# A change to a kernel

A Trainium2 kernel in raw Bass. Each change is traced through the code before it is run; then its result is given, and at the end why.

## The inputs

From the reference program:

~~~python
D_MODEL = 1024
BATCH = 1
SEQ = 512
DEPTH = 1
HEAD_DIM = 64
N_HEADS_TOTAL = D_MODEL // HEAD_DIM
A_HEADS = N_HEADS_TOTAL // 4
B_HEADS = 3 * N_HEADS_TOTAL // 8
C_HEADS = N_HEADS_TOTAL - A_HEADS - B_HEADS
C_KV_HEADS = 2
C_GROUP = C_HEADS // C_KV_HEADS
A_QK_DIM = HEAD_DIM // 2
A_V_DIM = HEAD_DIM
MOBA_BLOCK = 256
MOBA_TOPK = 3
MOBA_QCHUNK = 32
WINDOW = 128
DENSE_QBLOCK = 128
ALIBI_MAX = 8.0
A_Q_W = A_HEADS * 2 * A_QK_DIM
A_K_W = A_HEADS * 2 * A_QK_DIM
A_V_W = A_HEADS * A_V_DIM
B_W = B_HEADS * HEAD_DIM
C_Q_W = C_HEADS * HEAD_DIM
C_KV_W = C_KV_HEADS * HEAD_DIM
IN_WIDTH = A_Q_W + A_K_W + A_V_W + 3 * B_W + C_Q_W + 2 * C_KV_W
MIX_WIDTH = A_V_W + B_W + C_Q_W
PEER_HEADS = 8
PEER_NKEYS = 128
PEER_N = PEER_NKEYS * PEER_NKEYS
PEER_TOPK = 16
PEER_QDIM = 256
PEER_CHUNK = 128
N_MOD = 6
EPS = 1e-6
kernel_name = "hymba_diff_moba_swa_peer_adaln"
_drawn_inputs = setup_inputs
def setup_inputs(seed: int = 0) -> dict:
    key = jax.random.key(seed)
    ks = jax.random.split(key, 20)
    f32 = jnp.float32
    D = D_MODEL
    def nrm(k, shape, scale):
        return jax.random.normal(k, shape, f32) * scale
    return {
        "x": nrm(ks[0], (BATCH, SEQ, D), 1.0),
        "c": nrm(ks[1], (BATCH, D), 1.0),
        "norm1_g": 1.0 + nrm(ks[2], (DEPTH, D), 0.02),
        "norm2_g": 1.0 + nrm(ks[3], (DEPTH, D), 0.02),
        "w_ada": nrm(ks[4], (DEPTH, D, N_MOD * D), 0.5 * D ** -0.5),
        "b_ada": nrm(ks[5], (DEPTH, N_MOD * D), 0.02),
        "w_in": nrm(ks[6], (DEPTH, D, IN_WIDTH), D ** -0.5),
        "w_out": nrm(ks[7], (DEPTH, MIX_WIDTH, D), MIX_WIDTH ** -0.5),
        "lam_q1": nrm(ks[8], (DEPTH, A_QK_DIM), 0.1),
        "lam_k1": nrm(ks[9], (DEPTH, A_QK_DIM), 0.1),
        "lam_q2": nrm(ks[10], (DEPTH, A_QK_DIM), 0.1),
        "lam_k2": nrm(ks[11], (DEPTH, A_QK_DIM), 0.1),
        "subln_g": 1.0 + nrm(ks[12], (DEPTH, A_V_DIM), 0.02),
        "sinks": nrm(ks[13], (DEPTH, C_HEADS), 0.5),
        "peer_wq": nrm(ks[14], (DEPTH, D, PEER_HEADS * PEER_QDIM), D ** -0.5),
        "peer_keys": nrm(ks[15], (DEPTH, PEER_HEADS, 2, PEER_NKEYS, PEER_QDIM // 2), (PEER_QDIM // 2) ** -0.5),
        "peer_u": nrm(ks[16], (DEPTH, PEER_N, D), D ** -0.5),
        "peer_v": nrm(ks[17], (DEPTH, PEER_N, D), (PEER_HEADS * PEER_TOPK) ** -0.5),
        "final_g": 1.0 + nrm(ks[18], (D,), 0.02),
    }
def setup_inputs(seed=0):
    import zlib
    import numpy as np
    out = dict(_drawn_inputs(seed))
    spreads = {}
    factors = {'norm1_g': 8.0,
     'norm2_g': 8.0,
     'b_ada': 3.997,
     'lam_q1': 64.0,
     'lam_k1': 64.0,
     'lam_q2': 6.187,
     'lam_k2': 8.0,
     'subln_g': 8.0,
     'sinks': 64.0,
     'peer_wq': 3.691,
     'peer_keys': 3.719,
     'peer_u': 4.102,
     'peer_v': 3.717,
     'final_g': 8.142}
    for name, (base, spread) in spreads.items():
        noise = np.random.default_rng([zlib.crc32(name.encode()), seed]).standard_normal(out[name].shape)
        drawn = base * np.exp(spread * noise) if base else spread * noise
        out[name] = __import__('jax').numpy.asarray(drawn.astype(out[name].dtype))
    for name, factor in factors.items():
        out[name] = (out[name] * factor).astype(out[name].dtype)
    return out
~~~

## The kernel

This version passes the check below. Parts that the changes do not touch are left out, as marked.

~~~python
import numpy as np
import concourse.bass as bass
from concourse import mybir
from contextlib import ExitStack
P = 128
D, S = 1024, 512
KD = D // P
NT = S // P
HD = 64
NA, NB, NCH = 4, 6, 6
CG = NCH // 2
NHEADS = NA + NB + NCH
# ... lines 13 to 16 left out
GT = 1
DT = S - GT * P
GB = 32
# ... lines 20 to 47 left out
Q_TILES = [0, 1, 4, 5, 6, 10, 11, 12]
# ... lines 49 to 76 left out
def peer_block_kernel(nc, x, c_col, norm1_col, w_ada, b_ada, w_in, w_out, lam_vecs, subln_row, sinks_row,
# ... lines 78 to 81 left out
    with ctx:
# ... lines 83 to 88 left out
        def at(name, kib, shape, dt=f32):
            return nc.alloc_sbuf_tensor_at(name, shape, dt, offset=base + int(kib * 1024))
        x_sb = at("x_sb", 0, [P, NT, D])
        square = at("square", 16, [P, NT, D])
        h1_hi = at("h1_hi", 16, [P, KD, S], f32r)
        h1 = at("h1", 32, [P, KD, S])
        h1_lo = at("h1_lo", 32, [P, KD, S], f32r)
# ... lines 96 to 99 left out
        oT_lo = [at(f"oT_lo{j}", kib, [P, KD // 2, P], f32r) for j, kib in enumerate((188, 198))]
        Sb = at("Sb", 84, [P, 6, S])
# ... lines 102 to 104 left out
        qkT = at("qkT", 112, [P, QK_TILES, S])
# ... lines 106 to 109 left out
        g2_row = at("g2_row", 172, [P, D])
        mod_acc = at("mod_acc", 176, [P, 2, 512])
        sh_acc = at("sh_acc", 184, [P, D])
        o_tile = [at(f"o_tile{i}", kib, [P, D]) for i, kib in enumerate((140, 144, 180, 184))]
        o_sq = at("o_sq", 188, [P, NA * HD])
# ... lines 115 to 121 stand in the diff
        oT_last = at("oT_last", 180, [P, KD, P], f32r)
        oT_last_lo = at("oT_last_lo", 140, [P, KD, P], f32r)
        h2 = at("h2", 16, [P, NT, D])
        hT = at("hT", 24, [P, KD, P])
        keys = at("keys", 140, [P, 2 * PH, NKEYS])
# ... lines 127 to 134 stand in the diff
        topp = at("topp", 194, [P, NT, PH, TOPK], u32)
        side_u = at("side_u", 104, [P, 2, NT * PH * TOPK], u32)
        eidx = at("eidx", 197, [P, PH * TOPK], u32)
        gate = at("gate", 198, [P, NT, PH * TOPK])
        onehot = at("onehot", 48, [P, TOPK, PH * TOPK], bf16)
        iota_a = at("iota_a", 52, [P, TOPK, PH * TOPK], bf16)
        si16 = at("si16", 156, [P, NT, 2, TOPK, PH], bf16)
        side16 = at("side16", 158, [P, 2, NT, TOPK, PH], bf16)
        a_act = at("a_act", 20, [P, AHEAD, DT])
        y0 = at("y0", 32, [P, D])
        g_in = [at(f"g_in{j}", kib, [P, DT // GB, 4, GB]) for j, kib in enumerate((56, 182))]
        cols = at("cols", 56, [P, 3, DT])
        v_raw = [at(f"v_raw{j}", kib, [P, D]) for j, kib in enumerate((48, 52, 164, 190))]
        u_raw = at("u_raw", 96, [P, 2, D])
        u_hi = [at(f"u_hi{j}", kib, [P, D], f32r) for j, kib in enumerate((88, 80))]
        u_lo = [at(f"u_lo{j}", kib, [P, D], f32r) for j, kib in enumerate((92, 64))]
        v_hi = at("v_hi", 112, [P, 2, D], f32r)
        v_lo = at("v_lo", 120, [P, 2, D], f32r)
        g_out = [at("g_out0", 112, [P, P, GB]), at("g_out1", 140, [P, P, GB])]
        hot_j = at("hot_j", 128, [P, 2, 4, P])
        hot_i = at("hot_i", 132, [P, 2, 4, P])
        w_hi = [at(f"w_hi{j}", kib, [P, 2, DT], f32r) for j, kib in enumerate((128, 194))]
        w_lo = [at(f"w_lo{j}", kib, [P, 2, DT], f32r) for j, kib in enumerate((176, 179))]
        rows = [at(f"row{j}", k, [P, D]) for j, k in enumerate((84, 104, 108, 136, 160, 168,
# ... lines 159 to 161 left out
        w_hi_end = at("w_hi_end", 156, [P, TAIL, DT], f32r)
        w_lo_end = at("w_lo_end", 132, [P, TAIL, DT], f32r)
# ... lines 164 to 166 left out
        dist = sb("dist", [P, S])
# ... lines 168 to 201 left out
        wgt = sb("wgt", [P, 4])
# ... lines 203 to 223 left out
        s_wohi, s_wolo, s_othi = sem("w_out_hi_ready"), sem("w_out_lo_ready"), sem("o_hi_ready")
# ... lines 225 to 229 left out
        s_dv = sem("vector_steps")
# ... lines 231 to 242 left out
        s_hhi, s_hT = sem("h_hi_ready"), sem("hT_ready")
        s_u, s_v = [sem("u_loaded0"), sem("u_loaded1")], [sem(f"v_loaded{j}") for j in range(4)]
        s_uhi, s_ulo, s_vhi, s_vlo = sem("u_hi_ready"), sem("u_lo_ready"), sem("v_hi_ready"), sem("v_lo_ready")
# ... lines 246 to 251 left out
        s_x2, s_f2, s_fm, s_fs, s_res = (sem(n) for n in ("x2_ready", "x2_squares", "x2_mean", "x2_std", "result_ready"))
        gates = nc.dram_tensor("gates", [DT // GB, P, NCHUNK, GB], f32).ap()
        spill = nc.dram_tensor("spill", [SPILL, P, DT], f32).ap()
        y_bank = [[bank["S0"], bank["S1"]], [bank["S2"], bank["T0"]], [bank["T1"], bank["G"]]]
        def at_end(m):
            return isinstance(m, int) and m >= NCHUNK - TAIL
        def after(eng, s, n):
            if isinstance(n, int) and n < 1:
# ... lines 260 to 266 stand in the diff
            return pair.rearrange("p i (b t) -> p i b t", t=GB)
        def weight_pair(w, w_end, i, c):
            if at_end(i):
# ... lines 270 to 272 left out
        def within(i, last=NCHUNK - 1):
# ... lines 274 to 315 left out
        def done(eng, ins, s):
            tally[s.name] = tally.get(s.name, 0) + 1
            ins.then_inc(s, 1)
            eng.wait_ge(s, tally[s.name])
# ... lines 320 to 338 left out
        SUB_NORM_AT = [LAST[7] + n for n in (6, 10, 16, 17)]
        H2_SLOT = [0, 1, 1, 3]
# ... lines 341 to 348 stand in the diff
            if e < 4:
                eng.wait_ge(s_qfront, e - 1)
# ... lines 351 to 355 left out
        for J, (i, j) in enumerate(JOBS):
            for qt, kk, _, _ in plan[j][1]:
                for n in (TILES.index(qt), TILES.index(kk)):
                    if n not in known:
                        NEEDS[J] = NEEDS.get(J, []) + [n]
                        known.add(n)
            v = {"C": 3, "A": 7, "B": 12}[plan[j][0]]
            if v not in known:
                VALUES[J] = [v]
                known.add(v)
        block = ctx.enter_context(nc.Block())
        @block.tensor
        def _(pe):
# ... lines 369 to 401 left out
            def columns(s, acc):
# ... lines 403 to 411 left out
            columns(1, sh_acc).then_inc(full["G"], 1)
# ... lines 413 to 416 left out
            def first_two():
                banks = [bank["G"], bank["S0"]]
                for j in range(KD + 2):
                    for n in range(2):
# ... lines 421 to 429 left out
                        if 0 <= k < KD:
                            pe.wait_ge(s_h1hi, k + 1)
                            kk = slice(k * P, k * P + P)
# ... lines 433 to 444 left out
            def project(n, part):
# ... lines 446 to 450 left out
                for k in range(2 * part, 2 * part + 2):
                    kk = slice(k * P, k * P + P)
# ... lines 453 to 457 left out
            def project_v(n, part):
# ... lines 459 to 466 left out
                hi = w_in_hi[:, pair, :].rearrange("p a (k c) -> p a k c", k=KD)
                lo = w_in_lo[:, pair, :].rearrange("p a (k c) -> p a k c", k=KD)
# ... lines 469 to 510 left out
            def pv(J):
# ... lines 512 to 522 left out
                place = HD + n * HD if ahead else n * HD
# ... lines 524 to 589 left out
            for J in range(-2, N + 1):
# ... lines 591 to 634 left out
                if J == N - 2:
                    for b, tiles in EARLY_O:
                        o_columns_last(b, tiles)
# ... lines 638 to 652 left out
            def key_scores(e):
# ... lines 654 to 658 left out
                    if e % 4 == 3:
                        mm.then_inc(full[kb[i]], 1)
# ... lines 661 to 675 stand in the diff
                    emptied(("h2T", i, half))
            for e in range(2):
                take(f"S{e}", ("q", e))
                q_passes(e, slice(0, NT - 1)).then_inc(s_qfront, 1)
            for half in range(2):
                h2_columns(NT - 1, half, f"T{(N + 1 + half) % 2}")
            for e in range(2):
                b = f"S{e}"
                for k in range(KD):
                    pe.wait_ge(s_hT, k // 4 + 1)
                    mm = pe.matmul(bank[b][:, (NT - 1) * P:S], wq_raw[:, e, k * P:k * P + P], hT[:, k, :],
# ... lines 687 to 692 left out
            for e in range(2, 2 * PH):
                b = f"S{e % 3}"
                take(b, ("q", e))
                q_passes(e, slice(0, NT)).then_inc(full[b], 1)
                key_scores(e - 1)
            key_scores(2 * PH - 1)
            def a_chunk(i, c, part=range(KD)):
# ... lines 700 to 702 left out
                ps = bank[f"S{c % 2}" if early else f"O{c % 2}"]
                if part[0] == 0:
                    after(pe, s_gelu, i - 1)
                    pe.wait_ge(s_uhi, i + 1)
                    pe.wait_ge(s_ulo, i + 1)
# ... lines 708 to 716 stand in the diff
                a_chunk(i, i)
            for tile in range(NT - GT):
# ... lines 719 to 722 left out
                for n, m in enumerate((key_f[:, tile + GT, 0, :], key_f[:, tile + GT, 1, :], gate[:, tile + GT, :])):
# ... lines 724 to 730 left out
                for tb in range(4 * tile, 4 * tile + 4):
                    for b in range(GB // 4):
                        B = tb * (GB // 4) + b
# ... lines 734 to 742 left out
                for i in BETWEEN[tile + 1][:-1] if tile < NT - GT - 1 else BETWEEN[NT - GT]:
                    a_chunk(i, i)
            a_chunk(EARLY, 0)
            emptied(("cols", NT - GT - 1))
            pe.wait_ge(s_gt, DT // 4)
            pe.wait_ge(s_gelu, EARLY)
            def v_chunk(i, c):
# ... lines 750 to 753 left out
                for t in range(NT - GT):
                    tt = slice(t * P, t * P + P)
# ... lines 756 to 823 left out
        def _(sp):
# ... lines 825 to 843 left out
            for n, (s, first, last) in enumerate(ADA_PIECES):
                if n == 2:
                    sp.dma_start(x_sb[:, :, :], x[0].rearrange("(t p) d -> p t d", p=P)).then_inc(s_x, 16)
# ... lines 847 to 875 left out
            def load_w_out(k, s):
                sp.dma_start(w_outs[k][:, :], w_out[k * P:k * P + P, :]).then_inc(s, 16)
# ... lines 878 to 881 left out
            sp.dma_start(x_sb[:, :, :], x[0].rearrange("(t p) d -> p t d", p=P)).then_inc(s_x, 16)
# ... lines 883 to 950 left out
            for n in range(NT + 1):
# ... lines 952 to 954 left out
                sp.dma_start(out[0, i * P:i * P + P, part], x_sb[:, i, part]).then_inc(s_out, 16)
            sp.wait_ge(s_out, 16 * (NT + 1))
        @block.gpsimd
        def _(pool):
# ... lines 959 to 972 left out
            pool.affine_select(out=dist[:, :], in_=dist[:, :], compare_op=ALU.is_ge, fill=FAR, base=S - P,
                               pattern=[[-1, S]], channel_multiplier=1).then_inc(s_const, 1)
# ... lines 975 to 989 left out
            for i in range(NT):
                pool.wait_ge(s_ms, 2 + i)
                r = slice(NT + i, NT + i + 1)
                pool.tensor_tensor(rstd[:, r], ss[:, r], power[:, 0:1], ALU.pow).then_inc(s_std, 1)
            def wq_low(e):
                pool.wait_ge(s_qhi, e + 1)
                wq_place_free(pool, e)
                pool.tensor_tensor(wq_lo[e % 2][:, :], wq_raw[:, e % 4, :], wq_hi_of(e)[:, :].bitcast(f32),
# ... lines 998 to 1002 left out
            def split_u(i, c):
                if not within(i):
                    return
                if i == 1:
                    taken(pool, ("q", 2 * PH - 1))
                pool.wait_ge(s_uhi, i + 1)
                pool.tensor_tensor(u_lo[c % 2][:, :], u_raw[:, c % 2, :], u_hi[c % 2][:, :].bitcast(f32),
                                   ALU.subtract).then_inc(s_ulo, 1)
            def gather(n, c):
                if not within(n):
                    return
                place = place_of(n, c)
# ... lines 1015 to 1019 left out
                pool.tensor_copy(stage[:, place:place + 1], eidx[:, bass.ds(n, 1)]).then_inc(s_stg, 1)
                pool.wait_ge(s_stg, n + 1)
                pool.sem_inc(s_clear, 1)
                for table, slot in ((peer_u, 2 * place), (peer_v, 2 * place + 1)):
                    pool.indirect_dma_start(rows[slot][:, :], None, table[:, :],
                                            bass.IndirectOffsetOnAxis(stage[:, place:place + 1], 0))\
# ... lines 1026 to 1039 left out
        def _(act):
# ... lines 1041 to 1051 left out
            for i in range(NT):
                act.activation(square[:, i, :], x_sb[:, i, :], ACT.Square, accum_out=ss[:, i:i + 1]).then_inc(s_ss, 1)
# ... lines 1054 to 1056 left out
            for i in range(NT):
                act.activation(x_sb[:, i, :], x_sb[:, i, :], ACT.Identity, scale=rstd[:, i:i + 1]).then_inc(s_xn, 1)
            def win_high(n):
# ... lines 1060 to 1062 left out
                act.activation(w_in_hi[:, n % 3, :], w_raw[:, n % 3, :], ACT.Copy).then_inc(s_inhi, 1)
# ... lines 1064 to 1108 left out
            def take_pT(J):
# ... lines 1110 to 1113 left out
                act.activation(pT[:, J % 2, 0:n], ps[:, 0:n], ACT.Copy).then_inc(freeing(("pT", J)), 1)
            def take_oT(i):
                if i >= 1:
                    taken(act, ("y", i - 1, 1))
                for half in range(2):
                    ps = taken(act, ("oT", i, half))
                    act.activation(oT[:, 4 * half:4 * half + 4, :], ps[:, :].rearrange("p (a b) -> p a b", b=P),
                                   ACT.Copy).then_inc(s_othi, 1)
            def take_oT_first(tiles):
                key = ("oT_first", tiles[0])
                ps = taken(act, key)
                act.activation(oT[:, tiles[0]:tiles[-1] + 1, :],
                               ps[:, 0:len(tiles) * P].rearrange("p (a b) -> p a b", b=P), ACT.Copy)\
                   .then_inc(s_othi, 1)
            def take_oT_last(b, tiles):
                ps = taken(act, ("oT_last", b))
                act.activation(oT_last[:, tiles[0]:tiles[-1] + 1, :],
                               ps[:, 0:len(tiles) * P].rearrange("p (a b) -> p a b", b=P), ACT.Copy)\
                   .then_inc(s_othi, 1)
            def out_high(k):
# ... lines 1134 to 1137 left out
                    act.wait_ge(s_wout, 16 * 5)
                    unit_done(act, 19)
# ... lines 1140 to 1152 stand in the diff
                act.wait_ge(s_wq[e % 4], 16 * (e // 4 + 1))
                act.activation(wq_hi_of(e)[:, :], wq_raw[:, e % 4, :], ACT.Copy).then_inc(s_qhi, 1)
            for J in range(-1, N):
# ... lines 1156 to 1180 left out
                if J == TILE_END[0] + 3:
                    for tiles in AB_TILES:
                        take_oT_first(tiles)
# ... lines 1184 to 1204 left out
            def take_scores(g, i):
# ... lines 1206 to 1209 left out
                act.activation(sc[:, n % 8, :], ps[:, :], ACT.Copy).then_inc(freeing(("sc", g, i)), 1)
            def u_high(i, c):
# ... lines 1212 to 1215 left out
                act.activation(u_hi[c % 2][:, :], u_raw[:, c % 2, :], ACT.Copy).then_inc(s_uhi, 1)
            for e in range(2 * PH):
# ... lines 1218 to 1224 left out
                act.activation(qT[:, e % 3, :], ps[:, :], ACT.Copy).then_inc(freeing(("q", e)), 1)
# ... lines 1226 to 1243 left out
            def w_high(i, c):
# ... lines 1245 to 1251 left out
                act.activation(weight_pair(w_hi, w_hi_end, i, c), gate_pair(c), ACT.Copy).then_inc(s_whi, 1)
            def gelu(i, slot, c):
# ... lines 1254 to 1257 left out
                act.activation(a_act[:, bass.ds(slot, 1), :].rearrange("p o t -> p (o t)"),
                               bank[f"S{c % 2}" if early else f"O{c % 2}"][:, 0:DT], ACT.Gelu).then_inc(s_gelu, 1)
# ... lines 1260 to 1282 left out
            for tile in range(NT - GT):
                for tb in range(4 * tile, 4 * tile + 4):
                    i = beside(tb)
                    after(act, s_gst[tb % 2], 16 * (tb // 2))
                    for b in range(GB // 4):
                        act.wait_ge(s_gm, tb * (GB // 4) + b + 1)
# ... lines 1289 to 1294 left out
                    act.wait_ge(s_gt, (tb + 1) * (GB // 4))
# ... lines 1296 to 1324 left out
            def squares(i, half=None):
                part = slice(0, D) if half is None else slice(512 * half, 512 * half + 512)
                to = ss[:, 2 * NT + i:2 * NT + i + 1] if half is None else half_ss[:, 2 * i + half:2 * i + half + 1]
                act.activation(rows[2][:, part], x_sb[:, i, part], ACT.Square, accum_out=to).then_inc(s_f2, 1)
# ... lines 1329 to 1332 left out
            def parts_and_tile(m, c, late, numbers):
                parts(m, c, late, numbers)
                if isinstance(m, int) and m == NCHUNK - AHEAD - 4:
                    act.wait_ge(s_x2, 1)
# ... lines 1337 to 1340 left out
            for i in range(GT, NT):
                for half in range(2):
                    act.wait_ge(s_x2, 2 * i + half)
# ... lines 1344 to 1347 left out
        def _(dve):
            def bcast(ap, shape):
                return ap.to_broadcast(shape)
            for _, maps, scale, slope, _, _, _, _ in plan:
                half = slice(maps[0][2], maps[0][2] + HD)
                place = Q_TILES.index(maps[0][0])
# ... lines 1354 to 1358 left out
            dve.tensor_tensor(c_silu[:, :], c_in[:, :], c_tmp[:, :], ALU.mult).then_inc(s_silu, 1)
# ... lines 1360 to 1379 left out
            def mod_row(n):
# ... lines 1381 to 1389 left out
                ins.then_inc(freeing(("row", n)), 1)
# ... lines 1391 to 1414 left out
            dve.tensor_scalar(ss[:, 0:NT], ss[:, 0:NT], 1.0 / D, EPS, ALU.mult, ALU.add).then_inc(s_ms, 1)
# ... lines 1416 to 1427 left out
            dve.scalar_tensor_tensor(out=a1_col[:, :], in0=m_cols[:, 0:KD], scalar=1.0, in1=n1_col[:, :],
                                     op0=ALU.add, op1=ALU.mult).then_inc(freeing("mod_cols"), 1)
            win_low(2)
            emptied(dve, "mod_cols")
            for k in range(KD):
                ps = bank[turn[("xT", k)][0]]
                dve.wait_ge(s_h1hi, k + 1)
                if k % 2 == 0:
                    dve.tensor_scalar(h1[:, k, :], ps[:, :], a1_col[:, k:k + 1], sh1_col[:, k:k + 1],
                                      ALU.mult, ALU.add).then_inc(freeing(("xT", k)), 1)
# ... lines 1438 to 1442 left out
            dve.tensor_reduce(lam_s[:, 0:2], lam_prod[:, :, :], AX, ALU.add).then_inc(s_lp, 1)
# ... lines 1444 to 1475 left out
            def combine(J):
# ... lines 1477 to 1487 left out
                dve.scalar_tensor_tensor(out=one, in0=two, scalar=r, in1=one,
                                         op0=ALU.mult, op1=ALU.add).then_inc(s_comb, 1)
# ... lines 1490 to 1495 left out
            def group_out(g):
# ... lines 1497 to 1502 left out
                if kind == "C":
                    dve.wait_ge(s_es, i + 1)
                    done(dve, dve.tensor_tensor(sums, sums, esink[:, i * NCH:i * NCH + NCH], ALU.add), s_dv)
# ... lines 1506 to 1509 left out
                dve.tensor_tensor(o, ps[:, HD:HD + nh * HD].rearrange("p (h d) -> p h d", d=HD),
                                  r.unsqueeze(2).to_broadcast([P, nh, HD]), ALU.mult).then_inc(freeing(("o", g)), 1)
                if kind == "A":
                    emptied(dve, ("o", g))
                    sq = o_sq[:, :].rearrange("p (h d) -> p h d", d=HD)
                    done(dve, dve.tensor_tensor(sq, o, o, ALU.mult), s_dv)
                    done(dve, dve.tensor_reduce(sso[:, i * NA:i * NA + NA], sq, AX, ALU.add), s_dv)
            def sub_norm(i):
                o = o_tile[i][:, 0:NA * HD].rearrange("p (h d) -> p h d", d=HD)
                done(dve, dve.tensor_tensor(o, o, sso[:, i * NA:i * NA + NA].unsqueeze(2).to_broadcast([P, NA, HD]),
                                            ALU.mult), s_dv)
                done(dve, dve.tensor_tensor(o, o, subln[:, :].unsqueeze(1).to_broadcast([P, NA, HD]), ALU.mult), s_dv)
            def add_mixer(i, half):
                if i == 0:
                    dve.wait_ge(s_x, 32)
                at = slice(512 * half, 512 * half + 512)
                ps = taken(dve, ("y", i, half))
                dve.tensor_tensor(mod_acc[:, half, :], ps[:, :], g1_row[:, at], ALU.mult)\
                   .then_inc(freeing(("y", i, half)), 1)
                emptied(dve, ("y", i, half))
                ins = dve.tensor_tensor(x_sb[:, i, at], x_sb[:, i, at], mod_acc[:, half, :], ALU.add)
                done(dve, ins, s_x1 if half else s_dv)
            def norm_in(i):
                r = slice(NT + i, NT + i + 1)
                done(dve, dve.tensor_tensor_reduce(out=flat, in0=x_sb[:, i, :], in1=x_sb[:, i, :], scale=1.0,
                                                   scalar=0.0, op0=ALU.mult, op1=ALU.add, accum_out=ss[:, r]), s_dv)
                dve.tensor_scalar(ss[:, r], ss[:, r], 1.0 / D, EPS, ALU.mult, ALU.add).then_inc(s_ms, 1)
            def norm_out(i):
                r = slice(NT + i, NT + i + 1)
                dve.wait_ge(s_std, 2 + i)
                done(dve, dve.scalar_tensor_tensor(out=h2[:, H2_SLOT[i], :], in0=x_sb[:, i, :], scalar=rstd[:, r],
                                                   in1=a2_row[:, :], op0=ALU.mult, op1=ALU.mult), s_dv)
                own = h2[:, H2_SLOT[i], :]
                dve.tensor_tensor(own, own, sh2_row[:, :], ALU.add).then_inc(s_h2, 1)
# ... lines 1544 to 1557 stand in the diff
                dve.wait_ge(s_othi, O_KEYS.index(key) + 1)
                dve.tensor_tensor(lo, ps[:, 0:lo.shape[1] * P].rearrange("p (a b) -> p a b", b=P), hi.bitcast(f32),
                                  ALU.subtract).then_inc(freeing(key), 1)
            def o_low_last(b, tiles):
                part = slice(tiles[0], tiles[-1] + 1)
                o_low(("oT_last", b), oT_last[:, part, :], oT_last_lo[:, part, :])
            def wq_low(e, J):
                dve.wait_ge(s_qhi, e + 1)
                taken(dve, ("pT", J))
                dve.tensor_tensor(wq_lo[e][:, :], wq_raw[:, e, :], wq_hi_of(e)[:, :].bitcast(f32), ALU.subtract)\
                   .then_inc(s_qlo, 1)
            for J in range(-2, N):
# ... lines 1570 to 1587 left out
                if J == N - 1:
                    for b, tiles in EARLY_O:
                        o_low_last(b, tiles)
# ... lines 1591 to 1598 left out
                if J == LAST[7] + 2:
                    dve.tensor_scalar(sso[:, :], sso[:, :], 1.0 / HD, EPS, ALU.mult, ALU.add).then_inc(s_sso, 1)
# ... lines 1601 to 1682 left out
            def decode_all():
# ... lines 1684 to 1688 left out
                place, other = mod_acc[:, 0, :], mod_acc[:, 1, :]
# ... lines 1690 to 1693 left out
                done(dve, dve.tensor_copy(place, pos), s_dv)
                split_u(FIRST_LOW)
                done(dve, dve.tensor_scalar(one, one, -1.0, 0.0, ALU.add, ALU.max), s_dv)
                done(dve, dve.scalar_tensor_tensor(out=one, in0=two, scalar=-6.0, in1=one, op0=ALU.add, op1=ALU.max),
                     s_dv)
                done(dve, dve.scalar_tensor_tensor(out=one, in0=place, scalar=-48.0, in1=one, op0=ALU.add,
                                                   op1=ALU.max), s_dv)
                done(dve, dve.tensor_scalar(two, one, 8.0, 8.0, ALU.mult, ALU.add), s_dv)
                done(dve, dve.tensor_scalar(other, one, 4.0, 24.0, ALU.mult, ALU.add), s_dv)
                split_u(FIRST_LOW + 1)
                done(dve, dve.scalar_tensor_tensor(out=two, in0=one, scalar=16.0, in1=two, op0=ALU.mult, op1=ALU.min),
                     s_dv)
                done(dve, dve.scalar_tensor_tensor(out=other, in0=one, scalar=48.0, in1=other, op0=ALU.add,
# ... lines 1707 to 1711 left out
                done(dve, dve.tensor_tensor(side16[:, 1, :, :, :].rearrange("p t k h -> p t h k"),
                                            place.rearrange("p (t h k) -> p t h k", t=NT, h=PH),
                                            two.rearrange("p (t h k) -> p t h k", t=NT, h=PH), ALU.subtract), s_dv)
                dve.wait_ge(s_si, NT)
            def normalise():
                every = gate[:, :, :].rearrange("p t (h k) -> p (t h) k", k=TOPK)
                dve.wait_ge(s_ge, 1)
                done(dve, dve.tensor_reduce(gsum[:, :], every, AX, ALU.add), s_dv)
                done(dve, dve.reciprocal(gsum[:, :], gsum[:, :]), s_dv)
                done(dve, dve.tensor_tensor(every, every, gsum[:, :].unsqueeze(2).to_broadcast([P, NT * PH, TOPK]),
                                            ALU.mult), s_idx)
            def split_u(i):
                if i == FIRST_LOW:
                    dve.wait_ge(s_ulo, i)
                if i >= FIRST_LOW:
                    dve.wait_ge(s_uhi, i + 1)
                    dve.tensor_tensor(u_lo[i % 2][:, :], u_raw[:, i % 2, :], u_hi[i % 2][:, :].bitcast(f32),
                                      ALU.subtract).then_inc(s_ulo, 1)
            def decode(i, ready, chunks):
                for s in range(2):
                    done(dve, dve.tensor_tensor(onehot[:, :, :], side16[:, s, i, :, :].rearrange("p k h -> p (k h)")
                                                .unsqueeze(1).to_broadcast([P, TOPK, HK]), iota_a[:, :, :],
# ... lines 1734 to 1737 left out
                    done(dve, dve.tensor_tensor(hot, hot, si16[:, i, s, :, :].unsqueeze(2)
                                                .to_broadcast([P, TOPK, TOPK, PH]), ALU.mult), s_dv)
                    for n in chunks[s][1]:
                        split_u(n)
                    for half in (8, 4, 2):
                        done(dve, dve.tensor_tensor(onehot[:, 0:half, :], onehot[:, 0:half, :],
                                                    onehot[:, half:2 * half, :], ALU.add), s_dv)
                    hot = onehot[:, :, :].rearrange("p a (k h) -> p a k h", h=PH)
                    ins = dve.tensor_tensor(key_f[:, i, s, :].rearrange("p (h k) -> p k h", h=PH), hot[:, 0, :, :],
                                            hot[:, 1, :, :], ALU.add)
                    done(dve, ins, s_dv if s == 0 or i < GT else ready)
                    for n in chunks[s][2]:
                        split_u(n)
                if i < GT:
                    done(dve, dve.scalar_tensor_tensor(out=eidx[:, :], in0=key_f[:, i, 0, :], scalar=float(NKEYS),
                                                       in1=key_f[:, i, 1, :], op0=ALU.mult, op1=ALU.add), ready)
            decode_all()
            for tile in range(NT - GT):
                if tile == 0:
                    first, last = FIRST_LOW + 3, BETWEEN[0].stop
                    decode(GT, s_dv, [([first], [], [first + 1]), ([], [first + 2], [])])
                    normalise()
                    rest = list(range(first + 3, last))
                else:
                    rest = list(BETWEEN[tile])[1:]
                    decode(tile + GT, s_idx, [([], rest[0:1], rest[1:2]), ([], rest[2:3], rest[3:4])])
                    rest = rest[4:]
                if tile == NT - GT - 1:
# ... lines 1766 to 1773 left out
                for B in range(tile * P // 4, (tile + 1) * P // 4):
                    after(dve, s_gm, B - 1)
                    for tok in range(4):
                        n = 4 * B + tok
                        dve.tensor_scalar(hot_i[:, B % 2, tok, :], iota_k[:, :], cols[:, 0, n:n + 1],
                                          cols[:, 2, n:n + 1], ALU.is_equal, ALU.mult)
                    dve.tensor_tensor(hot_j[:, B % 2, :, :], iota_k[:, :].unsqueeze(1).to_broadcast([P, 4, P]),
                                      cols[:, 1, 4 * B:4 * B + 4].unsqueeze(2).to_broadcast([P, 4, P]),
                                      ALU.is_equal).then_inc(s_hot, 1)
                    if B % 4 == 3:
                        split_u(BETWEEN[tile].stop + B // 4 - 8 * tile + 1)
            for i in list(BETWEEN[3][1:]) + [EARLY]:
                split_u(i)
            done(dve, dve.memset(y0[:, :], 0.0), s_dv)
            dve.wait_ge(s_gm, DT // 4)
            def product(i, c):
                if not within(i):
                    return
                late = isinstance(i, int) and i >= MAIN
                dve.wait_ge(s_g[c // 4 % 2], 16 * (over(i, c, 8) + 1))
# ... lines 1794 to 1798 left out
                dve.tensor_tensor(gate_pair(c), by_block(a_act[:, slot:slot + 2, :]), gate_pair(c), ALU.mult)\
# ... lines 1800 to 1806 left out
            def row_sum(n, c):
                q = slice(c % 4, c % 4 + 1)
                dve.wait_ge(s_wgt, n + 1)
                after(dve, s_acc, n)
                place = place_of(n, c)
                dve.wait_ge(s_got[2 * place + 1], 16 * (over(n, c, RING) + 1))
                dve.scalar_tensor_tensor(out=y0[:, :], in0=rows[2 * place + 1][:, :], scalar=wgt[:, q], in1=y0[:, :],
                                         op0=ALU.mult, op1=ALU.add).then_inc(s_acc, 1)
            def split_v(i, c):
                end = at_end(i)
                hi, lo = (v_hi_end, v_lo_end) if end else (v_hi, v_lo)
                q = i % TAIL if end else c % 2
                dve.wait_ge(s_vhi, i + 1)
                if end:
                    dve.wait_ge(s_a, NCHUNK)
                dve.tensor_tensor(lo[:, q, :], v_raw[c % 4][:, :], hi[:, q, :].bitcast(f32), ALU.subtract)\
                   .then_inc(s_vlo, 1)
            def chunk(i, c, late, numbers):
# ... lines 1825 to 1831 left out
                for n, g in numbers:
                    after(dve, s_dot, n)
                    place = place_of(n, g)
                    dve.wait_ge(s_got[2 * place], 16 * (over(n, g, RING) + 1))
                    dve.scalar_tensor_tensor(out=rows[2 * place][:, :], in0=rows[2 * place][:, :], scalar=1.0,
                                             in1=h2[:, 0, :],
                                             op0=ALU.mult, op1=ALU.mult, accum_out=dots[:, g % 4:g % 4 + 1])\
# ... lines 1839 to 1841 left out
                for n, g in sums:
                    row_sum(n, g)
                if not late and within(i + NEXT):
                    q = (c + 1) % 2
                    dve.wait_ge(s_uhi, i + NEXT + 1)
                    dve.tensor_tensor(u_lo[q][:, :], u_raw[:, q, :], u_hi[q][:, :].bitcast(f32),
                                      ALU.subtract).then_inc(s_ulo, 1)
            last_y = rows[1][:, 0:512], rows[1][:, 512:1024]
            def mean_squares(i):
                r = slice(2 * NT + i, 2 * NT + i + 1)
                if i < GT:
                    dve.wait_ge(s_f2, 1)
                    dve.tensor_scalar(ss[:, r], ss[:, r], 1.0 / D, EPS, ALU.mult, ALU.add).then_inc(s_fm, 1)
                    return
                dve.wait_ge(s_f2, 1 + 2 * i)
                done(dve, dve.tensor_tensor(ss[:, r], half_ss[:, 2 * i:2 * i + 1], half_ss[:, 2 * i + 1:2 * i + 2],
                                            ALU.add), s_dv)
                dve.tensor_scalar(ss[:, r], ss[:, r], 1.0 / D, EPS, ALU.mult, ALU.add).then_inc(s_fm, 1)
            def last_norm(i):
                r = slice(2 * NT + i, 2 * NT + i + 1)
# ... lines 1862 to 1864 left out
                for part in (slice(0, 512), slice(512, D)) if i == NT - 1 else (slice(0, D),):
                    dve.scalar_tensor_tensor(out=x_sb[:, i, part], in0=x_sb[:, i, part], scalar=rstd[:, r],
                                             in1=fin_row[:, part], op0=ALU.mult, op1=ALU.mult).then_inc(s_res, 1)
            def chunk_and_tile(m, c, late, numbers):
                chunk(m, c, late, numbers)
                if not isinstance(m, int):
                    return
                if m == NCHUNK - 2 * AHEAD + 1:
                    dve.wait_ge(s_acc, PH * TOPK)
                    done(dve, dve.tensor_tensor(y0[:, :], y0[:, :], g2_row[:, :], ALU.mult), s_dv)
                if m == NCHUNK - 2 * AHEAD + 2:
                    dve.tensor_tensor(x_sb[:, 0, :], x_sb[:, 0, :], y0[:, :], ALU.add).then_inc(s_x2, 1)
                if m == NCHUNK - AHEAD - 2:
                    mean_squares(0)
                if m == NCHUNK - AHEAD:
                    last_norm(0)
            dve.wait_ge(s_gst[0], 16 * (BLOCKS // 2))
# ... lines 1882 to 1885 left out
            def last_half(i, half):
                part = slice(512 * half, 512 * half + 512)
                dve.wait_ge(s_yt, 2 * (i - GT) + half + 1)
                done(dve, dve.tensor_tensor(last_y[half], y_bank[i - GT][half][:, :], g2_row[:, part],
                                            ALU.mult), s_dv)
                ins = dve.tensor_tensor(x_sb[:, i, part], x_sb[:, i, part], last_y[half], ALU.add)
                ins.then_inc(s_x2, 1)
            last_half(GT, 0)
            last_half(GT, 1)
            for i in range(GT, NT):
# ... lines 1896 to 1931 left out
~~~

## The check

Each version is built for the chip and then run in the instruction-level simulator with its race detector on. The run must end, and the outputs must be finite and agree with the reference within bounds. A version can fail by a data race, a semaphore race, a deadlock, NaN or inf, wrong values, a read of memory that it has not written, or a refusal by the build. The simulator fills memory that was never written with NaN and refuses most reads of bytes that still belong to an earlier tile. The race detector takes semaphore waits and drains, with what follows from them, as order. Queue order serves between TensorE's matmuls and transposes, except in the row-tile case below; on another engine it does not order a compute instruction's write after an earlier compute instruction's read, whatever the distance. It also counts as data races, when nothing orders them, two engines on one PSUM bank and 32-partition quadrant, reads included; two matmuls from different row tiles of one tiling mode into one bank and quadrant; and two Pool instructions in which different Q7 cores both read or both write the same 16 partitions, the cores being counted from each operand's start partition. A wait on an engine's compute instruction covers its earlier compute instructions. Most reads of SBUF or PSUM bytes last written under another tensor's name are refused, padding included.

## Change 1, to the kernel above

~~~diff
--- before.py
+++ after.py
@@ -115,7 +115,7 @@
         pT = at("pT", 190, [P, 2, S])
         b_half = at("b_half", 194, [P, 3, 512])
         w_outs = [at(f"w_outs{k}", kib, [P, D]) for k, kib in enumerate((48, 52, 56, 60, 112, 116, 132, 136))]
-        wo_hi = [at(f"wo_hi{k}", kib, [P, D], f32r) for k, kib in enumerate((24, 28, 44, 76))]
+        wo_hi = [at(f"wo_hi{k}", kib, [P, D], f32r) for k, kib in enumerate((24, 28))]
         wo_hi_c = [at(f"wo_hi{k}", kib, [P, D], f32r) for k, kib in ((5, 194), (6, 104), (7, 108))]
         wo_lo = [at(f"wo_lo{k}", kib, [P, D], f32r) for k, kib in enumerate((48, 52, 56, 60, 112, 116, 132, 136))]
         v_r = at("v_r", 156, [P, NT, V_COLS], f32r)
@@ -127,8 +127,8 @@
         wq_raw = at("wq_raw", 96, [P, 4, D])
         wq_hi = [at(f"wq_hi{j}", kib, [P, D], f32r) for j, kib in enumerate((88, 80))]
         wq_lo = [at(f"wq_lo{j}", kib, [P, D], f32r) for j, kib in enumerate((92, 84))]
-        h_hi = at("h_hi", 32, [P, S // GB, KD, GB], f32r)
-        h_lo = at("h_lo", 64, [P, S // GB, KD, GB], f32r)
+        h_hi = at("h_hi", 32, [P, KD, S], f32r)
+        h_lo = at("h_lo", 64, [P, KD, S], f32r)
         sc = at("sc", 112, [P, 8, S])
         qT = at("qT", 128, [P, 3, S])
         si = at("si", 190, [P, NT, PH, 2, TOPK], u32)
@@ -260,7 +260,7 @@
                 return
             eng.wait_ge(s, n)
         def half_columns(h, i, half):
-            return h[:, i * P // GB:i * P // GB + P // GB, 4 * half:4 * half + 4, :].rearrange("p n a t -> p a n t")
+            return h[:, 4 * half:4 * half + 4, i * P:i * P + P]
         def gate_pair(c):
             return g_in[c // 4 % 2][:, :, c % 4:c % 4 + 2, :].rearrange("p b i t -> p i b t")
         def by_block(pair):
@@ -341,8 +341,14 @@
         def out_hi(k, half=None):
             if k == 4:
                 return v_r[:, :, 192:448] if half is None else v_r[:, 2 * half:2 * half + 2, 192:448]
+            if k in (2, 3):
+                last = (h_hi, h_lo)[k - 2][:, :, (NT - 1) * P:S]
+                return last if half is None else last[:, 4 * half:4 * half + 4, :]
             t = wo_hi[k] if k < 4 else wo_hi_c[k - 5]
             return t[:, :] if half is None else t[:, half * 512:half * 512 + 512]
+        def in_pieces(k, whole):
+            pieces = {2: KD, 3: KD, 4: NT}
+            return whole.rearrange("p (t c) -> p t c", t=pieces[k]) if k in pieces else whole
         def wq_hi_of(e):
             return wq_hi[e % 2]
         def wq_place_free(eng, e):
@@ -661,15 +667,15 @@
                 if e % 4 != 3:
                     mm.then_inc(s_qTu, 1)
             def q_passes(e, tiles):
-                blocks = slice(tiles.start * P // GB, tiles.stop * P // GB)
+                columns = slice(tiles.start * P, tiles.stop * P)
                 ps = bank[f"S{e % 3}"][:, tiles.start * P:tiles.stop * P]
                 pe.wait_ge(s_qhi, e + 1)
                 pe.wait_ge(s_qlo, e + 1)
                 for k in range(KD):
                     kk = slice(k * P, k * P + P)
-                    pe.matmul(ps, wq_hi_of(e)[:, kk], h_hi[:, blocks, k, :], start=(k == 0), stop=False)
-                    pe.matmul(ps, wq_hi_of(e)[:, kk], h_lo[:, blocks, k, :], start=False, stop=False)
-                    mm = pe.matmul(ps, wq_lo[e % 2][:, kk], h_hi[:, blocks, k, :], start=False, stop=(k == KD - 1))
+                    pe.matmul(ps, wq_hi_of(e)[:, kk], h_hi[:, k, columns], start=(k == 0), stop=False)
+                    pe.matmul(ps, wq_hi_of(e)[:, kk], h_lo[:, k, columns], start=False, stop=False)
+                    mm = pe.matmul(ps, wq_lo[e % 2][:, kk], h_hi[:, k, columns], start=False, stop=(k == KD - 1))
                 return mm
             for i in range(NT - 1):
                 for half in range(2):
@@ -708,9 +714,9 @@
                 q = c % 2
                 for k in part:
                     kk = slice(k * P, k * P + P)
-                    pe.matmul(ps[:, 0:DT], u_hi[q][:, kk], h_hi[:, GT * P // GB:S // GB, k, :], start=(k == 0), stop=False)
-                    pe.matmul(ps[:, 0:DT], u_hi[q][:, kk], h_lo[:, GT * P // GB:S // GB, k, :], start=False, stop=False)
-                    mm = pe.matmul(ps[:, 0:DT], u_lo[q][:, kk], h_hi[:, GT * P // GB:S // GB, k, :], start=False, stop=(k == KD - 1))
+                    pe.matmul(ps[:, 0:DT], u_hi[q][:, kk], h_hi[:, k, GT * P:S], start=(k == 0), stop=False)
+                    pe.matmul(ps[:, 0:DT], u_hi[q][:, kk], h_lo[:, k, GT * P:S], start=False, stop=False)
+                    mm = pe.matmul(ps[:, 0:DT], u_lo[q][:, kk], h_hi[:, k, GT * P:S], start=False, stop=(k == KD - 1))
                 if part[-1] == KD - 1:
                     mm.then_inc(s_a, 1)
             for i in BETWEEN[0][:-1]:
@@ -1140,13 +1146,12 @@
                 if k == 4:
                     taken(act, ("o", 2 * NT - 1))
                 raw = w_outs[k][:, :]
-                act.activation(out_hi(k), raw.rearrange("p (t c) -> p t c", t=NT) if k == 4 else raw, ACT.Copy)\
-                   .then_inc(s_wohi, 1)
+                act.activation(out_hi(k), in_pieces(k, raw), ACT.Copy).then_inc(s_wohi, 1)
             def take_h2T(i, half):
                 ps = taken(act, ("h2T", i, half))[:, :].rearrange("p (a b) -> p a b", b=P)
                 if i == NT - 1:
                     act.activation(hT[:, 4 * half:4 * half + 4, :], ps, ACT.Copy).then_inc(s_hT, 1)
-                act.activation(half_columns(h_hi, i, half), ps.rearrange("p a (n t) -> p a n t", t=GB), ACT.Copy)                   .then_inc(s_hhi, 1)
+                act.activation(half_columns(h_hi, i, half), ps, ACT.Copy).then_inc(s_hhi, 1)
             def wq_high(e):
                 if e >= 2:
                     wq_place_free(act, e)
@@ -1544,14 +1549,12 @@
             def h_low(i, half):
                 ps = taken(dve, ("h2T", i, half))
                 dve.wait_ge(s_hhi, 2 * i + half + 1)
-                dve.tensor_tensor(half_columns(h_lo, i, half), ps[:, :].rearrange("p (a n t) -> p a n t", a=4, t=GB),
+                dve.tensor_tensor(half_columns(h_lo, i, half), ps[:, :].rearrange("p (a b) -> p a b", b=P),
                                   half_columns(h_hi, i, half).bitcast(f32), ALU.subtract)\
                    .then_inc(freeing(("h2T", i, half)), 1)
             def out_low(k):
                 dve.wait_ge(s_wohi, OUT_ORDER.index(k) + 1)
-                raw, lo, hi = w_outs[k][:, :], wo_lo[k][:, :], out_hi(k)
-                if k == 4:
-                    raw, lo = (a.rearrange("p (t c) -> p t c", t=NT) for a in (raw, lo))
+                raw, lo, hi = in_pieces(k, w_outs[k][:, :]), in_pieces(k, wo_lo[k][:, :]), out_hi(k)
                 dve.tensor_tensor(lo, raw, hi.bitcast(f32), ALU.subtract).then_inc(s_wolo, 1)
             def o_low(key, hi, lo):
                 ps = taken(dve, key)
~~~

### Trace

1. Hunks in order.
- `wo_hi`: list cut to two tensors, at 24 and 28 KiB. The ones at 44 and 76 KiB go.
- `h_hi`, `h_lo`: layout changes from `[P, S // GB, KD, GB]` to `[P, KD, S]`, still at 32 and 64 KiB.
- `half_columns`: now a `[P, 4, 128]` slice.
- `out_hi`: k = 2, 3 use the last 128 columns of `h_hi` and `h_lo`. New helper `in_pieces`.
- `q_passes`, `a_chunk`: the moving operands become `[:, k, columns]`.
- ACT: `out_high` and `take_h2T` are rewritten.
- DVE: `h_low` and `out_low` are rewritten.

2. Sizes. Each of the two tensors is 8*512*4 = 16384 bytes per partition, before and after. `h_hi` is 32..48 KiB and `h_lo` is 64..80 KiB. In the old layout a 32-token block takes 8*32*4 = 1 KiB, so tile 0 is 32..36 (and 64..68) and tile 3 is 44..48 (and 76..80). In the new layout contraction piece k takes 2 KiB, with tile i at 512*i bytes inside it. Every tile is now spread over the whole 16 KiB. So anything that shared one tile's old space must be retraced.

3. Shapes of the out projection pieces. `in_pieces(2, raw)` makes `p (t c)` with t = 8, so `[P, 8, 128]`. `out_hi(2)` is `h_hi[:, :, 384:512]`, also `[P, 8, 128]`. Half 1 takes pieces 4..7, which are columns 512..1023 of the weight row. For k = 4, t = 4 and c = 256, as before. `out_low` uses the same split for raw, lo and hi. The indices agree.

4. Do tiles 0 to 2 of h overwrite the weights held in tile 3? `take_h2T(0, 0)` writes columns 0..127 of pieces 0..3; the weights hold columns 384..511. Tile 2 writes 256..383. The elements are disjoint. The tile 3 write waits on the transposes of `h2` for tile 3, which come from `x_sb` after `add_mixer(3, half)`, so after the out projection that reads the weights. That order holds.

5. Are the newly touched bytes free when `out_high(2)` and `out_high(3)` run? At 32..48 lay `h1_lo`, read by the projections. The printed `unit_done(act, 19)` stands in `out_high`, and 2560 input columns make units 0..19. The condition around it and the tensors at 64..80 (lines 96 to 99) are left out, so this part cannot be fully closed.

6. Transposed h. `ps` viewed `p (a b)` with b = 128 gives `[P, 4, 128]`, equal to `half_columns`. DVE reads one PSUM operand and one SBUF operand, which is legal. `q_passes(e, slice(0, 3))` reads columns 0..383, all written; `slice(0, NT)` reads 512. `a_chunk` reads 128..511, which is DT = 384. Values are right if the bytes survive.

7. Who else lives in 32..48 and 64..80 while `a_chunk` runs? Two printed tensors do: `u_lo = [... enumerate((92, 64))]`, so `u_lo1` is 64..68, and `y0 = at("y0", 32, ...)`, 32..36. In the old layout both sat exactly on tile 0, which `a_chunk` skips with `GT * P // GB` = 4. In the new layout 64..68 is pieces k = 0 and 1 of `h_lo`, columns 0..511, and 32..36 is pieces 0 and 1 of `h_hi`.

8. Follow `u_lo1`. Pool `split_u(1, 1)` does `taken(pool, ("q", 2 * PH - 1))`, waits `s_uhi >= 2`, and writes `u_lo[1]`, 64..68 KiB, all 1024 elements. The wait on ("q", 15) covers the last `q_passes`, which was the last reader of tile 0. PE then issues `key_scores(15)` and the chunks of `BETWEEN[0][:-1]`. Chunk 0 waits for `s_uhi >= 1` and `s_ulo >= 1`, then reads `h_lo[:, k, 128:512]` with k = 0 at 64.5..66 KiB and k = 1 at 66.5..68 KiB.

9. Does anything order Pool's write after chunk 0's reads? `split_u` is printed whole and has no wait on `s_a`. Its `s_uhi` wait comes from ACT's `u_high(1)`, whose own waits are at lines 1212 to 1215, left out. Reuse of `u_hi[1]` at 80 KiB needs only `wq_hi[1]` to be finished, not chunk 0. Nothing printed makes chunk 0 complete first, nor chunk 0 come before the write. PE read against Pool write on the same bytes is a data race. The pattern repeats later: the split for chunk 3 rewrites 64..68 while chunk 2 reads `h_lo`, and freeing that slot needs only chunk 1.

10. Even if that were ordered, chunk 1 waits `s_ulo >= 2` and then reads `h_lo[:, 0, 128:512]`, whose bytes were last written as `u_lo1`. That is a read under another name, refused, and the numbers would be wrong as well. It comes after Pool's write, hence after the race of step 9, unless Pool's write precedes chunk 0, where both meet.

11. Follow `y0`. DVE runs `done(dve, dve.memset(y0[:, :], 0.0), s_dv)` after the splits up to `EARLY`, with no wait on `s_a` before it. PE's later chunks, `EARLY` and the main loop's, read `h_hi[:, 0, 128:512]` at 32.5..34 KiB. A second race and a second foreign read, later in the run.

12. Weighing. The weight pieces in tile 3's columns look consistent. The layout change destroys the sharing of tile 0's space by `u_lo1` and `y0`. The first conflict met is Pool's write of `u_lo[1]` beside chunk 0's reads of `h_lo`; ACT must first make `u_hi[1]` and Pool then needs a 1024-element subtraction, so PE is likely already in chunk 0. The refused read in chunk 1 follows closely and is the main alternative. The forecast is a data race.

Verdict before the run: it fails with a data race (chance of passing: 3 in 100).

### Result

The version failed with a data race.

~~~text
RaceCondition: Single-core race (core 0)
WRITE(u_lo1_139) without proper synchronization with prior op READ(h_lo_114) which is PE instruction #1782, but this WRITE is only synchronized with PE instructions through #1772.
Prior Instruction I-2531 :  PE Matmult out=[dt.float32@bank_S0_set:[[512, 128], [1, 384]]] in=[dt.float32r@h_lo_114_set+128:[[4096, 128], [1, 384]], dt.float32r@u_hi0_136_set:[[1024, 128], [1, 128]]] start_tensor_calc=False stop_tensor_calc=False tile_size=(128, 128) tile_position=(0, 0) 
Current Instruction I-7488 :  PL TensorTensor wait:S[u_hi_ready]>=2 out=[dt.float32r@u_lo1_139_set:[[1024, 128], [1, 1024]]] in=[dt.float32@u_raw_135_set+1024:[[2048, 128], [1, 1024]], dt.float32@u_hi1_137_set:[[1024, 128], [1, 1024]]] op=AluOpType.subtract  update:S[u_lo_ready]++1
~~~

## Why change 1 failed

Another version passed the same check. Against the failing version:

~~~diff
--- before.py
+++ after.py
@@ -141,13 +141,13 @@
         si16 = at("si16", 156, [P, NT, 2, TOPK, PH], bf16)
         side16 = at("side16", 158, [P, 2, NT, TOPK, PH], bf16)
         a_act = at("a_act", 20, [P, AHEAD, DT])
-        y0 = at("y0", 32, [P, D])
+        y0 = at("y0", 32, [P, KD, S])[:, :, 0:P]
         g_in = [at(f"g_in{j}", kib, [P, DT // GB, 4, GB]) for j, kib in enumerate((56, 182))]
         cols = at("cols", 56, [P, 3, DT])
         v_raw = [at(f"v_raw{j}", kib, [P, D]) for j, kib in enumerate((48, 52, 164, 190))]
         u_raw = at("u_raw", 96, [P, 2, D])
         u_hi = [at(f"u_hi{j}", kib, [P, D], f32r) for j, kib in enumerate((88, 80))]
-        u_lo = [at(f"u_lo{j}", kib, [P, D], f32r) for j, kib in enumerate((92, 64))]
+        u_lo = [at("u_lo0", 92, [P, KD, P], f32r)[:, :, :], h_lo[:, :, 0:P]]
         v_hi = at("v_hi", 112, [P, 2, D], f32r)
         v_lo = at("v_lo", 120, [P, 2, D], f32r)
         g_out = [at("g_out0", 112, [P, P, GB]), at("g_out1", 140, [P, P, GB])]
@@ -261,6 +261,8 @@
             eng.wait_ge(s, n)
         def half_columns(h, i, half):
             return h[:, 4 * half:4 * half + 4, i * P:i * P + P]
+        def by_k(row):
+            return row.rearrange("p (k c) -> p k c", k=KD)
         def gate_pair(c):
             return g_in[c // 4 % 2][:, :, c % 4:c % 4 + 2, :].rearrange("p b i t -> p i b t")
         def by_block(pair):
@@ -716,7 +718,7 @@
                     kk = slice(k * P, k * P + P)
                     pe.matmul(ps[:, 0:DT], u_hi[q][:, kk], h_hi[:, k, GT * P:S], start=(k == 0), stop=False)
                     pe.matmul(ps[:, 0:DT], u_hi[q][:, kk], h_lo[:, k, GT * P:S], start=False, stop=False)
-                    mm = pe.matmul(ps[:, 0:DT], u_lo[q][:, kk], h_hi[:, k, GT * P:S], start=False, stop=(k == KD - 1))
+                    mm = pe.matmul(ps[:, 0:DT], u_lo[q][:, k, :], h_hi[:, k, GT * P:S], start=False, stop=(k == KD - 1))
                 if part[-1] == KD - 1:
                     mm.then_inc(s_a, 1)
             for i in BETWEEN[0][:-1]:
@@ -1012,7 +1014,7 @@
                 if i == 1:
                     taken(pool, ("q", 2 * PH - 1))
                 pool.wait_ge(s_uhi, i + 1)
-                pool.tensor_tensor(u_lo[c % 2][:, :], u_raw[:, c % 2, :], u_hi[c % 2][:, :].bitcast(f32),
+                pool.tensor_tensor(u_lo[c % 2], by_k(u_raw[:, c % 2, :]), by_k(u_hi[c % 2][:, :]).bitcast(f32),
                                    ALU.subtract).then_inc(s_ulo, 1)
             def gather(n, c):
                 if not within(n):
@@ -1728,7 +1730,7 @@
                     dve.wait_ge(s_ulo, i)
                 if i >= FIRST_LOW:
                     dve.wait_ge(s_uhi, i + 1)
-                    dve.tensor_tensor(u_lo[i % 2][:, :], u_raw[:, i % 2, :], u_hi[i % 2][:, :].bitcast(f32),
+                    dve.tensor_tensor(u_lo[i % 2], by_k(u_raw[:, i % 2, :]), by_k(u_hi[i % 2][:, :]).bitcast(f32),
                                       ALU.subtract).then_inc(s_ulo, 1)
             def decode(i, ready, chunks):
                 for s in range(2):
@@ -1787,7 +1789,7 @@
                         split_u(BETWEEN[tile].stop + B // 4 - 8 * tile + 1)
             for i in list(BETWEEN[3][1:]) + [EARLY]:
                 split_u(i)
-            done(dve, dve.memset(y0[:, :], 0.0), s_dv)
+            done(dve, dve.memset(y0, 0.0), s_dv)
             dve.wait_ge(s_gm, DT // 4)
             def product(i, c):
                 if not within(i):
@@ -1813,7 +1815,7 @@
                 after(dve, s_acc, n)
                 place = place_of(n, c)
                 dve.wait_ge(s_got[2 * place + 1], 16 * (over(n, c, RING) + 1))
-                dve.scalar_tensor_tensor(out=y0[:, :], in0=rows[2 * place + 1][:, :], scalar=wgt[:, q], in1=y0[:, :],
+                dve.scalar_tensor_tensor(out=y0, in0=by_k(rows[2 * place + 1][:, :]), scalar=wgt[:, q], in1=y0,
                                          op0=ALU.mult, op1=ALU.add).then_inc(s_acc, 1)
             def split_v(i, c):
                 end = at_end(i)
@@ -1847,7 +1849,7 @@
                 if not late and within(i + NEXT):
                     q = (c + 1) % 2
                     dve.wait_ge(s_uhi, i + NEXT + 1)
-                    dve.tensor_tensor(u_lo[q][:, :], u_raw[:, q, :], u_hi[q][:, :].bitcast(f32),
+                    dve.tensor_tensor(u_lo[q], by_k(u_raw[:, q, :]), by_k(u_hi[q][:, :]).bitcast(f32),
                                       ALU.subtract).then_inc(s_ulo, 1)
             last_y = rows[1][:, 0:512], rows[1][:, 512:1024]
             def mean_squares(i):
@@ -1874,9 +1876,9 @@
                     return
                 if m == NCHUNK - 2 * AHEAD + 1:
                     dve.wait_ge(s_acc, PH * TOPK)
-                    done(dve, dve.tensor_tensor(y0[:, :], y0[:, :], g2_row[:, :], ALU.mult), s_dv)
+                    done(dve, dve.tensor_tensor(y0, y0, by_k(g2_row[:, :]), ALU.mult), s_dv)
                 if m == NCHUNK - 2 * AHEAD + 2:
-                    dve.tensor_tensor(x_sb[:, 0, :], x_sb[:, 0, :], y0[:, :], ALU.add).then_inc(s_x2, 1)
+                    dve.tensor_tensor(by_k(x_sb[:, 0, :]), by_k(x_sb[:, 0, :]), y0, ALU.add).then_inc(s_x2, 1)
                 if m == NCHUNK - AHEAD - 2:
                     mean_squares(0)
                 if m == NCHUNK - AHEAD:
~~~

The new layout `h_lo = at("h_lo", 64, [P, KD, S], f32r)` spreads every token tile over 64..80 KiB, while `u_lo[1]` keeps its place at 64..68 KiB. Those bytes are now pieces k = 0 and 1, all 512 columns.

PE's chunk 0 reads `h_lo[:, k, GT * P:S]`. I-2531 is its k = 0 read, at element offset 128 with 384 columns, beside `u_hi0`. Pool's `split_u` for i = 1 waits for `("q", 2 * PH - 1)` and `s_uhi >= 2`, then writes all 1024 elements of `u_lo1`. Those waits cover PE only through #1772; the read is #1782. The deciding rule is the check's: only waits, drains and what follows from them order Pool's write after PE's read.

Formerly the same waits sufficed: 64..68 held exactly tile 0, which chunks skip by `GT * P // GB` = 4.

The repair's `h_lo[:, :, 0:P]`, with `by_k` and `u_lo[q][:, k, :]`, puts the low part into columns 0..127, last read by `q_passes`. It is a real cure, and `y0` gets the same treatment in `h_hi`.

A chip is harmed too: chunk 1 must wait for `s_ulo >= 2` and then reads low-part weights in place of `h_lo`.

The trace in hindsight. Steps 7 to 9 decided it: recounted, `u_lo1` covers pieces 0 and 1, chunk 0 reads 64.5..66 and 66.5..68 KiB, and the message names that very pair.

Step 9 rested partly on the left-out waits of `u_high`; the message settles them, since coverage ends at #1772. Step 5's open doubt, whether the new weight places are free, is settled for the simulator by the passing version, which keeps them. The foreign read of step 10 and the `y0` conflict of step 11 were not run. The passing version has neither: both tensors now take only columns 0..127, which `a_chunk`'s moving operands do not read.

To carry over. When a shared buffer's axes are reordered, recompute in bytes which slices each tensor placed over it now covers, and check that its old waits cover the last reader of those slices.
